# A change to a kernel

A Trainium2 kernel in raw Bass for eight cores. Each change is traced through the code before it is run; then its result is given, and at the end why.

## The inputs

From the reference program:

~~~python
D_MODEL = 1024
BATCH = 16
SEQ = 256
DEPTH = 4
DEC_BATCH = 4
DEC_SEQ = 1024
PAST_LEN = 256
GRID_W = 64
N_MIXERS = 2
N_DIFF_LAYERS = (DEPTH + 1) // 2
N_NA_LAYERS = DEPTH // 2
DIFF_DK = 64
DIFF_DV = 2 * DIFF_DK
DIFF_HEADS = D_MODEL // (2 * DIFF_DK)
NA_DH = 64
NA_HEADS = D_MODEL // NA_DH
NA_KH_MAX = 8
NA_KW = 16
NA_QB_W = 16
NA_KB_W = NA_QB_W + NA_KW
D_FF = 4 * D_MODEL
ROPE_BASE = 10000.0
EPS = 1e-6
NEG_INF = -1e30
def setup_inputs(seed: int = 0) -> dict:
    key = jax.random.key(seed)
    ks = jax.random.split(key, 40)
    def nrm(k, shape, scale=1.0):
        return jax.random.normal(k, shape, jnp.float32) * scale
    D = D_MODEL
    return {
        "x_prompt": nrm(ks[0], (BATCH, SEQ, D)),
        "x_sample": nrm(ks[1], (DEC_BATCH, DEC_SEQ, D)),
        "cache_diff_k": nrm(ks[2], (DEC_BATCH, N_DIFF_LAYERS, PAST_LEN, DIFF_HEADS, 2 * DIFF_DK)),
        "cache_diff_v": nrm(ks[3], (DEC_BATCH, N_DIFF_LAYERS, PAST_LEN, DIFF_HEADS, DIFF_DV)),
        "cache_na_k": nrm(ks[4], (DEC_BATCH, N_NA_LAYERS, PAST_LEN, NA_HEADS, NA_DH)),
        "cache_na_v": nrm(ks[5], (DEC_BATCH, N_NA_LAYERS, PAST_LEN, NA_HEADS, NA_DH)),
        "c": nrm(ks[6], (DEC_BATCH, D)),
        "c_ctx": nrm(ks[7], (D,)),
        "w_ada": nrm(ks[8], (DEPTH, D, 6 * D), 0.5 * D ** -0.5),
        "b_ada": nrm(ks[9], (DEPTH, 6 * D), 0.01),
        "norm_mix_g": 1.0 + nrm(ks[10], (DEPTH, D), 0.02),
        "norm_mlp_g": 1.0 + nrm(ks[11], (DEPTH, D), 0.02),
        "w_fc1": nrm(ks[12], (DEPTH, D, D_FF), D ** -0.5),
        "w_fc2": nrm(ks[13], (DEPTH, D_FF, D), D_FF ** -0.5),
        "w_qkv_diff": nrm(ks[14], (N_DIFF_LAYERS, D, 3 * D), D ** -0.5),
        "w_o_diff": nrm(ks[15], (N_DIFF_LAYERS, DIFF_HEADS * DIFF_DV, D), (DIFF_HEADS * DIFF_DV) ** -0.5),
        "q_norm_diff_g": 1.0 + nrm(ks[16], (N_DIFF_LAYERS, DIFF_DK), 0.02),
        "k_norm_diff_g": 1.0 + nrm(ks[17], (N_DIFF_LAYERS, DIFF_DK), 0.02),
        "lambda_q1": nrm(ks[18], (N_DIFF_LAYERS, DIFF_DK), 0.1),
        "lambda_k1": nrm(ks[19], (N_DIFF_LAYERS, DIFF_DK), 0.1),
        "lambda_q2": nrm(ks[20], (N_DIFF_LAYERS, DIFF_DK), 0.1),
        "lambda_k2": nrm(ks[21], (N_DIFF_LAYERS, DIFF_DK), 0.1),
        "subln_g": 1.0 + nrm(ks[22], (N_DIFF_LAYERS, DIFF_DV), 0.02),
        "w_qkv_na": nrm(ks[23], (N_NA_LAYERS, D, 3 * D), D ** -0.5),
        "w_o_na": nrm(ks[24], (N_NA_LAYERS, NA_HEADS * NA_DH, D), (NA_HEADS * NA_DH) ** -0.5),
        "q_norm_na_g": 1.0 + nrm(ks[25], (N_NA_LAYERS, NA_DH), 0.02),
        "k_norm_na_g": 1.0 + nrm(ks[26], (N_NA_LAYERS, NA_DH), 0.02),
        "rel_bias_na": nrm(ks[27], (N_NA_LAYERS, NA_HEADS, 2 * NA_KH_MAX - 1, 2 * NA_KW - 1), 0.1),
    }
~~~

## The kernel

This version passes the check below. Parts that the changes do not touch are left out, as marked.

~~~python
import math
from contextlib import ExitStack
import numpy as np
import concourse.bass as bass
import concourse.mybir as mybir
from concourse.bass_utils import run_bass_kernel_spmd
F32 = mybir.dt.float32
BF16 = mybir.dt.bfloat16
AF = mybir.ActivationFunctionType
ALU = mybir.AluOpType
AX = mybir.AxisListType
D = 1024
NT = 1024
DEPTH = 4
L_CTX = 256
EPS = 1e-6
MASKED = -30000.0
N_CORES = 8
NS = 4
def is_na(l):
    return l % 2 == 1
def spread(groups, extra):
    out = []
    for i, g in enumerate(groups):
        out += g + extra.get(i, [])
    return out
def late_norm(l, w, start):
    got = {start: [("nsq", l, w, 7, 1), ("nrs", l, w, 1)]}
    for i in range(4):
        got[start + 1 + i] = [("nap", l, w, 2 * i, 1), ("nap", l, w, 2 * i + 1, 1)]
    return got
def proj_order(l):
    groups, back = [], []
# ... lines 34 to 56 left out
    extra = late_norm(l, 0, 0) if l > 0 else {0: [("nrs", l, 0, 1)], **{
        1 + i: [("nap", l, 0, 2 * i, 1), ("nap", l, 0, 2 * i + 1, 1)] for i in range(4)}}
    if is_na(l):
        extra[43] = [("vex", l)]
        tail.append(("vxm", l))
    return [("ones", l)] + spread(groups, extra) + tail
def diff_order(l):
    ada = [("ada", 0, s) for s in range(4, 12)] + [("ada", 1, s) for s in range(4)] if l == 0 else \
        [("ada", l + 1, s) for s in range(12)]
    tiles = [(u, kb) for u in range(16) for kb in range(10)]
    out = [("ds", l) + tiles[0], ("ds", l) + tiles[1]]
    for n, (u, kb) in enumerate(tiles):
        if n + 2 < len(tiles):
            out.append(("ds", l) + tiles[n + 2])
        out.append(("dv", l, u, kb))
        if kb == 1 and u < len(ada):
            out.append(ada[u])
        if u > 0 and kb in (1, 3, 6):
            out.append(("de", l, u - 1, {1: 1, 3: 2, 6: 3}[kb]))
        if kb == 9:
            out.append(("de", l, u, 0))
    return out, [[("de", l, 15, 1)], [("de", l, 15, 2)], [("de", l, 15, 3)]]
def na_order(l):
# ... lines 80 to 86 left out
    for n, it in enumerate(stream):
        if n + 3 < len(stream):
            out.append(stream[n + 3])
        if it[0] == "ns":
            out.append(("nv",) + it[1:])
            if it[3] == 4:
                out.append(("ne", l, it[2]))
                if it[2] + 4 < 16:
                    out.append(("bt", l, it[2] + 4))
    return [("bt", l, 2), ("bt", l, 3)] + out, [[("nt", l, 15)]]
def o_order(l, late):
    groups = [[("o", l, m, hf)] for hf in range(2) for m in range(8)]
    extra = {}
    for i, items in enumerate(late):
        extra[i] = list(items)
    for n in range(16):
        m, hf = n % 8, n // 8
        if (m, hf) != (7, 1):
            extra[n + 2 if n < 14 else 15] = extra.get(n + 2 if n < 14 else 15, []) + [("nsq", l, 1, m, hf)]
    extra[9] = extra[9] + [("nrs", l, 1, 0)]
    for i in range(4):
        extra[10 + i] = extra[10 + i] + [("nap", l, 1, 2 * i, 0), ("nap", l, 1, 2 * i + 1, 0)]
    return [("modd", l, 1)] + spread(groups, extra)
F2_ORDER = [(m, hf) for m in range(6) for hf in range(2)] + [(6, 0), (7, 0), (6, 1), (7, 1)]
def mlp_order(l):
    pairs = [(s, hf) for s in (0, 1) for hf in (0,)] + [(s, 1) for s in (0, 1)]
    pairs += [(s, hf) for s in range(2, 8) for hf in range(2)]
    groups = [[("f1", l, 4 * s + m4, hf)] for s, hf in pairs for m4 in range(4)]
    extra = late_norm(l, 1, 0)
    ada = {0: [("ada", 1, s) for s in range(4, 12)], 1: [("ada", 2, s) for s in range(12)]}.get(l, [])
    cut = len(ada) // 2
    for i, it in enumerate(ada[:cut]):
        extra[20 + 7 * i] = [it]
    out = spread(groups, extra)
    late_modd = [("modd", l + 1, 0)] if l + 1 < DEPTH else []
    if l + 1 < DEPTH and is_na(l + 1):
        out += [("bt", l + 1, u) for u in range(2)]
    elif l + 1 < DEPTH:
        out.append(("tab", l + 1))
    for g, (m, hf) in enumerate(F2_ORDER):
        for q in range(4):
            out.append(("f2", l, m, hf, q))
            if l + 1 < DEPTH and q == 1 and g > 0:
                pm, phf = F2_ORDER[g - 1]
                out.append(("nsq", l + 1, 0, pm, phf))
                if (pm, phf) == (7, 0):
                    out += late_modd
                    out.append(("nrs", l + 1, 0, 0))
                    out += [("nap", l + 1, 0, c, 0) for c in range(8)]
            if l + 1 == DEPTH and q == 3:
                out.append(("y", m, hf))
        if g % 2 == 1 and cut + g // 2 < len(ada):
            out.append(ada[cut + g // 2])
    return out
def whole_order():
    out = [("ada", 0, s) for s in range(4)]
    out += [("nsq", 0, 0, c, hf) for hf in range(2) for c in range(8)]
    out += [("modd", 0, 0), ("nrs", 0, 0, 0)] + [("nap", 0, 0, c, 0) for c in range(8)] + [("tab", 0)]
    for l in range(DEPTH):
        out += proj_order(l)
        att, late = na_order(l) if is_na(l) else diff_order(l)
        out += att + o_order(l, late) + mlp_order(l)
    return with_loads(out)
def slab_key(it):
    kind = it[0]
# ... lines 152 to 165 left out
    first, last = {}, {}
    for n, it in enumerate(order):
# ... lines 168 to 174 left out
    for n, it in enumerate(order):
# ... lines 176 to 181 left out
NA_PARTS = {
# ... lines 183 to 188 left out
def build_program():
    nc = bass.Bass("TRN2", target_bir_lowering=False)
    order = whole_order()
    seen, nth, at = {}, {}, {}
    for n, it in enumerate(order):
        nth[it] = seen.get(it[0], 0)
        seen[it[0]] = nth[it] + 1
        at[it] = n
    last_use = {}
    for it in order:
# ... lines 199 to 201 left out
    for n, it in enumerate(order):
# ... lines 203 to 217 left out
    stream_na = {}
    for l in (1, 3):
        for it in order:
            if it[0] in ("ns", "nt") and it[1] == l:
                stream_na[it] = sum(1 for k in stream_na if k[1] == l)
    na_slot = {(it[1], n): it for it, n in stream_na.items()}
    def count(kind, it):
        return sum(1 for k in order[:at[it]] if k[0] == kind)
    kth = {}
    for it in order:
        if it[0] == "qf" and it[2] == 1:
            kth[it[1:]] = len(kth)
    def f2_n(l, m, hf):
        return 16 * l + F2_ORDER.index((m, hf))
    def diff_nth(it):
        return nth[it] - 32 * (it[1] // 2)
    ada_before = {it: count("ada", it) for it in order if it[0] in ("modd", "qk", "qn", "v", "de")}
    ot_before = {it: sum(1 for k in order[:at[it]] if k[0] == "de" and k[3] == 3) for it in order if it[0] == "ada"}
    CONST_SP, CONST_POOL = 16 * 8, 16 * 5
    def din(name, shape):
        return nc.dram_tensor(name, list(shape), F32, kind="ExternalInput").ap()
    def dout(name, shape):
        return nc.dram_tensor(name, list(shape), F32, kind="ExternalOutput").ap()
# ... lines 241 to 263 left out
    bias_d = din("bias", (2, 16, 128, 2048))
    y_d = dout("y", (128, 8, NT))
    nk_d = dout("nk", (DEPTH, 8, 128, NT))
    nv_d = dout("nv", (DEPTH, NT, D))
    es = ExitStack()
    with es:
        def sb(name, shape, dt):
            return es.enter_context(nc.sbuf_tensor(name, list(shape), dt))
        def sem(name):
            return es.enter_context(nc.semaphore(name))
        xT = sb("xT_sb", (128, 8, NT), F32)
# ... lines 275 to 286 left out
        PT = [work[:, 27136 + i * 1024:27136 + (i + 1) * 1024] for i in range(6)]
        PT32 = [work32[:, 13568 + i * 512:13568 + (i + 1) * 512] for i in range(6)]
        t1, t2, kst = PT32[0:2], PT32[2:4], PT32[4:6]
        qO = sb("qO", (128, 8, NT), BF16)
# ... lines 291 to 294 left out
        bt = [tabs[:, 0:2048], tabs[:, 2048:4096], hT32[:, 0:2048], hT32[:, 2048:4096]]
        bt = [b.rearrange("p (h n) -> p h n", h=2) for b in bt]
        tw = [sb("tw%d" % i, (128, 512), F32) for i in range(2)]
        twb = [t.bitcast(BF16) for t in tw]
        vst = [sb("vst%d" % i, (128, 512), F32) for i in range(2)]
        rs = [sb("rs%d" % i, (128, 512), F32) for i in range(2)]
        xs = [sb("xs%d" % i, (128, 512), F32) for i in range(2)]
        xsb = [t.bitcast(BF16) for t in xs]
# ... lines 303 to 306 left out
        rsn_osb = sb("rsn_osb", (128, 1040), F32)
        rsn = [rsn_osb[:, 0:512], rsn_osb[:, 512:1024]]
        osb = rsn_osb.rearrange("p (a n) -> p a n", a=8)
        modT = sb("modT", (128, DEPTH, 48), F32)
        modv = sb("modv", (128, DEPTH, 16), F32)
        badaT = sb("badaT", (128, DEPTH * 48), F32)
        gnorm = sb("gnorm", (128, DEPTH * 16), F32)
# ... lines 314 to 332 left out
        ps = es.enter_context(nc.psum_tensor("ps", [128, 4096], F32))
# ... lines 334 to 344 left out
        v_mm, v_act, v_bf, v_st = sem("v_mm"), sem("v_act"), sem("v_bf"), [sem("v_st0"), sem("v_st1")]
        vex_ld, vex_ok, bt_ld = sem("vex_ld"), sem("vex_ok"), [sem("bt_ld%d" % i) for i in range(4)]
        sd_mm, ex_d, av_d, ed_c, ed_u, ed_s, ed_t, ed_q, ed_ss, ed_ln, ed_rs, ed_on, ed_tr, ot_d = [
            sem(k) for k in ("sd_mm", "ex_d", "av_d", "ed_c", "ed_u", "ed_s", "ed_t", "ed_q", "ed_ss", "ed_ln", "ed_rs",
                             "ed_on", "ed_tr", "ot_d")]
        sn_mm, add_n, ex_n, av_n, en_rz, en_on, en_tr, ot_n = [
            sem(k) for k in ("sn_mm", "add_n", "ex_n", "av_n", "en_rz", "en_on", "en_tr", "ot_n")]
        o_mm, o_dve = sem("o_mm"), sem("o_dve")
        f1_mm, f1_relu, f1_sq, f2_mm, f2_dve = [sem(k) for k in ("f1_mm", "f1_relu", "f1_sq", "f2_mm", "f2_dve")]
        y_st = sem("y_st")
        def half(hf):
            return slice(hf * 512, (hf + 1) * 512)
        def bank(b):
            return ps[:, b * 512:(b + 1) * 512]
        def acc_d(a):
            return ps[:, (4 + a // 3) * 512 + (a % 3) * 130:(4 + a // 3) * 512 + (a % 3) * 130 + 129]
        def accs_d(b):
            na = (3, 3, 2)[b]
            return ps[:, (4 + b) * 512:(4 + b) * 512 + na * 130].rearrange("p (a n) -> p a n", n=130)[:, :, 0:129]
        def nsq_slot(it):
            return nsb[nth[it] % 4]
        def slab(it):
            return slabs[slab_buf[slab_key(it)]]
        def ring_bank(it):
            n = ring_a[it] - a_layer[it[1]]
            return (0, 1, 2, 3, 6, 7)[n % 6] if is_na(it[1]) else n % 4
        block = es.enter_context(nc.Block())
        @block.sync
        def sync_program(e):
# ... lines 374 to 381 left out
            e.dma_start(out=flag[:], in_=flag1_d).then_inc(const_sp, 16)
            e.dma_start(out=xT[:, :, half(1)], in_=x_d[:, :, half(1)]).then_inc(x_ld[1], 16)
            for it in order:
                kind, n = it[0], nth[it]
                if kind == "tab":
                    if n >= 1:
                        e.wait_ge(add_n, 48)
                    e.dma_start(out=tab[0], in_=cos_d).then_inc(tab_ld, 16)
                    e.dma_start(out=tab[1], in_=sin_d).then_inc(tab_ld, 16)
                elif kind == "bt":
# ... lines 392 to 397 left out
                        e.wait_ge(v_mm, 16 * (l + 1))
                    else:
                        e.wait_ge(add_n, 3 * (16 * (l // 2) + u - 3))
                    e.dma_start(out=bt[u % 4], in_=bias_d[l // 2, u].rearrange("p (h n) -> p h n", h=2)) \
                        .then_inc(bt_ld[u % 4], 16)
                elif kind == "v":
                    l, s, t = it[1:]
                    e.wait_ge(v_act, n + 1)
                    e.dma_start(out=nv_d[l][t * 128:(t + 1) * 128, half(s)], in_=vst[n % 2][:]) \
                        .then_inc(v_st[n % 2], 16)
                elif kind == "qf" and it[2] == 1:
                    l, X, c, hf = it[1:]
# ... lines 410 to 412 left out
                elif kind == "vex":
                    l = it[1]
                    e.wait_ge(v_bf, 16 * (l + 1))
                    e.wait_ge(ones_ok, l + 1)
                    for h in range(2):
# ... lines 418 to 421 left out
                elif kind == "y":
                    m, hf = it[1:]
                    e.wait_ge(f2_dve, f2_n(DEPTH - 1, m, hf) + 1)
                    e.dma_start(out=y_d[:, m, half(hf)], in_=xT[:, m, half(hf)]).then_inc(y_st, 16)
            e.wait_ge(v_st[0], 16 * 8 * DEPTH)
            e.wait_ge(v_st[1], 16 * 8 * DEPTH)
# ... lines 428 to 431 left out
        def pool_program(e):
# ... lines 433 to 449 left out
            for it in order:
# ... lines 451 to 508 left out
                elif kind == "de" and it[3] == 1:
                    U = 16 * (it[1] // 2) + it[2]
# ... lines 511 to 515 left out
        def pe_program(e):
            def ring_free(it):
# ... lines 518 to 532 left out
                else:
                    e.wait_ge(q_t1, diff_nth(old) + 1)
            e.wait_ge(const_sp, CONST_SP)
            e.wait_ge(const_pool, CONST_POOL)
            e.wait_ge(lam_p, 4)
            e.matmul(ps[:, 7 * 512:7 * 512 + 4], onesf[:, :], lamp[:, :], start=True, stop=True).then_inc(lam_mm, 1)
            for it in order:
                kind, n = it[0], nth[it]
# ... lines 541 to 543 left out
                if kind == "ada":
# ... lines 545 to 549 left out
                        e.wait_ge(ada_ok, n)
                    if ot_before[it]:
                        e.wait_ge(ot_d, ot_before[it])
                    for m in range(4):
                        for kc in range(8):
                            ins = e.matmul(ps[:, b * 512 + m:b * 512 + m + 1],
                                           slab(it)[:, kc * 512 + m * 128:kc * 512 + (m + 1) * 128],
                                           scb[:, kc:kc + 1], start=kc == 0, stop=kc == 7)
                    ins.then_inc(ada_mm, 1)
                elif kind == "nsq":
                    l, w, c, hf = it[1:]
                    if w == 1 and c == 0 and hf == 0:
                        if is_na(l):
                            e.wait_ge(ot_n, 16 * (l // 2 + 1))
                        else:
                            e.wait_ge(ed_c, 48 * (l // 2 + 1))
# ... lines 566 to 597 left out
                            ._wait_ge(q_cp, r + 1).then_inc(q_ro, 1)
                elif kind == "ds":
                    l, u, kb = it[1:]
                    c, hq = u // 2, u % 2
                    if n % 160 == 0:
                        e.wait_ge(q_t1, 32 * (l // 2 + 1))
                        e.wait_ge(v_act, 16 * (l + 1))
                        e.wait_ge(att_ld, 48 * (l + 1))
                    if kb == 0:
                        e.wait_ge(q_fin, nth["qf", l, 0, c, hq] + 1)
                    if kb in (0, 4) and hq == 0:
                        e.wait_ge(k_bf, kth[l, 1, c, kb // 4] + 1)
                    if n >= 2:
                        e.wait_ge(ex_d, n - 1)
# ... lines 612 to 616 left out
                    ins.then_inc(sd_mm, 1)
                elif kind == "dv":
                    l, u, kb = it[1:]
                    c, hq = u // 2, u % 2
                    U = 16 * (l // 2) + u
                    if n % 160 == 0:
                        e.wait_ge(v_bf, 16 * (l + 1))
                        e.wait_ge(ones_ok, l + 1)
                        e.wait_ge(q_ln, 32 * (l + 1))
                        e.wait_ge(q_t2, 32 * (l // 2 + 1))
                    e.wait_ge(ex_d, n + 1)
                    for a in range(8):
# ... lines 629 to 632 left out
                        V = V1d if own else Vsd
# ... lines 634 to 637 left out
                elif kind == "de" and it[3] == 3:
                    l, u = it[1:3]
                    U = 16 * (l // 2) + u
                    if U >= 1:
                        e.wait_ge(ot_d, U)
                    e.wait_ge(ada_ok, ada_before[it])
                    e.wait_ge(ed_on, U + 1)
                    for qb in range(4):
                        ins = e.matmul(ps[:, 7 * 512 + qb * 128:7 * 512 + (qb + 1) * 128],
                                       twb[U % 2][:, qb * 128:(qb + 1) * 128], identb[:], start=True, stop=True)
                    ins.then_inc(ed_tr, 1)
                elif kind == "ns":
                    l, u, k = it[1:]
                    c, h = u // 2, u % 2
                    R = stream_na[it]
                    if R == 0:
                        e.wait_ge(q_fin, 32 * (l + 1))
                        e.wait_ge(v_act, 16 * (l + 1))
                        e.wait_ge(att_ld, 48 * (l + 1))
                        e.wait_ge(k_bf, 16 * (l + 1))
                    if R >= 3:
                        old = na_slot[l, R - 3]
                        if old[0] == "ns":
                            e.wait_ge(ex_n, nth[old] + 1)
                        else:
                            e.wait_ge(ot_n, nth[old] + 1)
                    ex0 = 64 if h == 0 else 0
                    for p in range(2):
                        rows = slice(64 * p, 64 * p + 64)
                        o0 = (2 * (R % 3) + p) * 512
# ... lines 668 to 676 left out
                        else:
# ... lines 678 to 682 left out
                            ins = e.matmul(ps[:, o0 + mo:o0 + mo + 384], kg, q2[:, (k - 3) * 128:(k - 3) * 128 + 384],
                                           start=True, stop=True)
                    ins.then_inc(sn_mm, 1)
                elif kind == "nv":
                    l, u, k = it[1:]
                    c, h = u // 2, u % 2
                    U = 16 * (l // 2) + u
                    if n % 80 == 0:
                        e.wait_ge(v_bf, 16 * (l + 1))
                        e.wait_ge(ones_ok, l + 1)
                    if n % 80 == 3:
                        e.wait_ge(vex_ok, l // 2 + 1)
                    e.wait_ge(ex_n, n + 1)
                    for p in range(2):
                        if k == 0 and U >= 1:
                            e.wait_ge(en_on, U)
                        parts = [(qb, 128 * qb, 128, "c", False) for qb in range(4)] if k < 2 else NA_PARTS[k]
                        for qb, col, w, blk, every in parts:
                            if blk == "c":
                                V = Vsn[:, k, 2 * c + p, 0:65]
                            elif blk == "ex":
                                V = Vsn[:, 2 + h, 2 * c + p, 0:65]
                            elif every:
                                V = V1n[:, 4 * h + int(blk[1]), 2 * c + p, 0:65]
                            else:
                                V = Vsn[:, 3 + 2 * h + int(blk[1]), 2 * c + p, 0:65]
# ... lines 709 to 714 left out
                elif kind == "nt":
                    l, u = it[1:]
                    U = 16 * (l // 2) + u
                    R = stream_na[it]
                    if R >= 3:
                        e.wait_ge(ex_n, nth[na_slot[l, R - 3]] + 1)
                    e.wait_ge(en_on, U + 1)
                    for qb in range(4):
                        o0 = 2 * (R % 3) * 512 + qb * 128
                        ins = e.matmul(ps[:, o0:o0 + 128], twb[U % 2][:, qb * 128:(qb + 1) * 128], identb[:],
                                       start=True, stop=True)
                    ins.then_inc(en_tr, 1)
                elif kind == "o":
                    l, m, hf = it[1:]
                    if n % 16 < 4:
                        if is_na(l):
                            e.wait_ge(ex_n, 80 * (l // 2 + 1))
                            e.wait_ge(ot_n, 16 * (l // 2) + 15)
                        else:
                            e.wait_ge(ex_d, 160 * (l // 2 + 1))
                    else:
                        e.wait_ge(o_dve, n - 3)
                    for kc in range(8):
                        if m == 0:
                            e.wait_ge(ot_n if is_na(l) else ot_d, 16 * (l // 2) + 2 * kc + hf + 1)
                        ins = e.matmul(bank(n % 4), slab(it)[:, kc * 512 + (m % 4) * 128:kc * 512 + (m % 4) * 128 + 128],
                                       qO[:, kc, half(hf)], start=kc == 0, stop=kc == 7)
                    ins.then_inc(o_mm, 1)
                elif kind == "f1":
                    l, f, hf = it[1:]
                    if n % 64 < 4:
                        e.wait_ge(o_dve, 16 * l + 12 + n % 4 + 1)
                    else:
                        e.wait_ge(f1_relu, n - 3)
                    for kc in range(8):
                        if f == 0:
                            e.wait_ge(n_h, nth["nap", l, 1, kc, hf] + 1)
                        ins = e.matmul(bank(n % 4), slab(it)[:, kc * 512 + (f % 4) * 128:kc * 512 + (f % 4) * 128 + 128],
                                       h3[:, kc, half(hf)], start=kc == 0, stop=kc == 7)
# ... lines 754 to 770 left out
        def act_program(e):
# ... lines 772 to 774 left out
            for it in order:
# ... lines 776 to 802 left out
                elif kind == "qk":
                    l, X, c, hf = it[1:]
                    b = bank(ring_bank(it))
                    if n >= 2:
                        e.wait_ge(q_bo, n - 1)
                    e.activation(out=sqb[n % 2], in_=b, func=AF.Square)._wait_ge(q_mm, n + 1).then_inc(q_sq, 1)
                    if not is_na(l):
                        r = diff_nth(it)
                        if r >= 2:
                            e.wait_ge(q_ro, r - 1)
                        e.activation(out=tqb[r % 2], in_=b, func=AF.Copy).then_inc(q_cp, 1)
                elif kind == "qn":
                    if n >= 2:
# ... lines 816 to 820 left out
                elif kind == "v":
                    if n >= 2:
                        e.wait_ge(v_bf, n - 1)
                        e.wait_ge(v_st[n % 2], 16 * (n // 2))
                    e.activation(out=vst[n % 2][:], in_=bank(ring_bank(it)), func=AF.Copy) \
                        ._wait_ge(v_mm, n + 1).then_inc(v_act, 1)
                elif kind == "ds":
                    l, u, kb = it[1:]
# ... lines 829 to 837 left out
                elif kind == "de" and it[3] == 2:
                    U = 16 * (it[1] // 2) + it[2]
# ... lines 840 to 843 left out
                elif kind == "ns":
                    l, u, k = it[1:]
                    R = stream_na[it]
# ... lines 847 to 849 left out
                        e.wait_ge(k_st[n % 80 - 4], 16 * 8 * (l + 1))
                    if n >= 6:
                        e.wait_ge(av_n, n - 5)
                    if k >= 2:
                        e.wait_ge(add_n, 3 * (16 * (l // 2) + u) + k - 1)
                    e.activation(out=PT[n % 80 % 6], in_=ps[:, 1024 * (R % 3):1024 * (R % 3) + 1024], func=AF.Exp) \
                        ._wait_ge(sn_mm, n + 1).then_inc(ex_n, 1)
                elif kind == "f1":
                    if n >= 4:
                        e.wait_ge(f1_sq, n - 3)
# ... lines 860 to 862 left out
        def dve_program(e):
# ... lines 864 to 877 left out
            for it in order:
# ... lines 879 to 947 left out
                        ._wait_ge(vex_ld, 16 * 8 * (l // 2 + 1)).then_inc(vex_ok, 1)
                elif kind == "de":
                    l, u, part = it[1:]
                    c, hq = u // 2, u % 2
                    i = l // 2
                    U = 16 * i + u
                    rz, ss, o = erz[U % 2], ess[U % 2], rs[U % 2]
# ... lines 955 to 976 left out
                    elif part == 1:
                        e.tensor_reduce(out=ss[:, 0:4], in_=xs[1].rearrange("p (b n) -> p b n", b=4), axis=AX.X,
                                        op=ALU.add)._wait_ge(ed_q, U + 1).then_inc(ed_ss, 1)
                    elif part == 2:
                        if u == 0:
# ... lines 982 to 988 left out
                    else:
                        e.tensor_scalar(qO[:, c, half(hq)], bank(7), subg2[:, i:i + 1], None, op0=ALU.mult) \
                            ._wait_ge(ed_tr, U + 1).then_inc(ot_d, 1)
                elif kind == "ns" and it[3] >= 2:
                    l, u, k = it[1:]
                    R = stream_na[it]
                    cols = {2: slice(256, 768), 3: slice(0, 512), 4: slice(512, 1024)}[k]
                    S2 = ps[:, 1024 * (R % 3):1024 * (R % 3) + 1024].rearrange("p (h n) -> p h n", h=2)
                    e.wait_ge(bt_ld[u % 4], 16 * (4 * (l // 2) + u // 4 + 1))
                    e.tensor_tensor(out=S2, in0=S2, in1=bt[u % 4][:, :, cols], op=ALU.add) \
                        ._wait_ge(sn_mm, n + 1).then_inc(add_n, 1)
                elif kind == "ne":
                    l, u = it[1:]
                    U = 16 * (l // 2) + u
# ... lines 1003 to 1006 left out
                    if U >= 2:
                        e.wait_ge(en_tr, U - 1)
                        e.wait_ge(en_on, U - 1)
                    O = ps[:, 3072:4096].rearrange("p (h n) -> p h n", h=2)[:, :, 0:264]
                    O = O.rearrange("p h (b n) -> p h b n", n=66)
                    rz4 = rz.rearrange("p (h b) -> p h b", h=2)
                    e.reciprocal(out=rz4, in_=O[:, :, :, 64]).then_inc(en_rz, 1)
                    e.tensor_tensor(out=twb[U % 2][:, 0:512].rearrange("p (b h e) -> p h b e", b=4, h=2),
                                    in0=O[:, :, :, 0:64], in1=rz4.unsqueeze(3).to_broadcast([128, 2, 4, 64]),
                                    op=ALU.mult)._wait_ge(en_rz, U + 1).then_inc(en_on, 1)
                elif kind == "nt":
                    l, u = it[1:]
                    U = 16 * (l // 2) + u
                    e.tensor_copy(out=qO[:, u // 2, half(u % 2)], in_=bank(2 * (stream_na[it] % 3))) \
                        ._wait_ge(en_tr, U + 1).then_inc(ot_n, 1)
                elif kind == "o":
                    l, m, hf = it[1:]
                    e.scalar_tensor_tensor(out=xT[:, m, half(hf)], in0=bank(n % 4), scalar=modT[:, l, 16 + m:17 + m],
                                           in1=xT[:, m, half(hf)], op0=ALU.mult, op1=ALU.add) \
                        ._wait_ge(o_mm, n + 1).then_inc(o_dve, 1)
                elif kind == "f1":
                    l, f, hf = it[1:]
# ... lines 1029 to 1053 left out
def _token_order():
    half, g, b, r, e = np.meshgrid(np.arange(2), np.arange(4), np.arange(4), np.arange(4), np.arange(8),
                                   indexing="ij")
    return ((4 * g + r) * 64 + 32 * half + 8 * b + e).reshape(-1)
def _rope_tables(tokens):
    n_freq = 16
    freqs = (np.float32(10000.0) ** (-np.arange(n_freq, dtype=np.float32) / np.float32(n_freq))).astype(np.float32)
    ang_row = (tokens // 64).astype(np.float32)[None, :] * freqs[:, None]
    ang_col = (tokens % 64).astype(np.float32)[None, :] * freqs[:, None]
    ang = np.zeros((128, NT), np.float32)
    for p in range(128):
        d = p % 64
        ang[p] = ang_row[d % 16] if d < 32 else ang_col[d % 16]
    return np.cos(ang).astype(np.float32), np.sin(ang).astype(np.float32)
# ... lines 1068 to 1072 left out
    for half in range(2):
# ... lines 1074 to 1102 left out
_NC_CACHE = {}
def kernel(x_prompt, x_sample, cache_diff_k, cache_diff_v, cache_na_k, cache_na_v, c, c_ctx,
# ... lines 1105 to 1111 left out
    def col_t(v, ncol):
        return np.asarray(v, np.float32).reshape(ncol, 128).T
    def slabs_of(w, n):
        w = np.asarray(w, np.float32)
        k, m = w.shape[0] // 128, w.shape[1] // n
        return w.reshape(k, 128, n, m).transpose(2, 1, 0, 3).reshape(n, 128, k * m)
# ... lines 1118 to 1147 left out
    def chunks_t(x):
        return f(x.T.reshape(8, 128, NT).transpose(1, 0, 2))
# ... lines 1150 to 1172 left out
    R = res.results
    def tokens_of(y):
        return y.transpose(2, 1, 0).reshape(NT, D)
# ... lines 1176 to 1179 left out
    def gather(per_core, H):
        out = np.concatenate([a.reshape(2, 4, 256, D).transpose(1, 0, 2, 3) for a in per_core], axis=0)
        return np.ascontiguousarray(out.reshape(16, 2, 256, H, D // H)).astype(np.float32)
# ... lines 1183 to 1187 left out
~~~

## The check

Each version is built for the chip and then run in the instruction-level simulator with its race detector on. The run must end, and the outputs must be finite and agree with the reference within bounds. A version can fail by a data race, a semaphore race, a deadlock, NaN or inf, wrong values, a read of memory that it has not written, or a refusal by the build. The simulator fills memory that was never written with NaN and refuses most reads of bytes that still belong to an earlier tile.

## Change 1, to the kernel above

~~~diff
--- before.py
+++ after.py
@@ -60,6 +60,7 @@
         extra[43] = [("vex", l)]
         tail.append(("vxm", l))
     return [("ones", l)] + spread(groups, extra) + tail
+O_EARLY = (5, 6)
 def diff_order(l):
     ada = [("ada", 0, s) for s in range(4, 12)] + [("ada", 1, s) for s in range(4)] if l == 0 else \
         [("ada", l + 1, s) for s in range(12)]
@@ -73,6 +74,8 @@
             out.append(ada[u])
         if u > 0 and kb in (1, 3, 6):
             out.append(("de", l, u - 1, {1: 1, 3: 2, 6: 3}[kb]))
+        if kb == 8 and 9 <= u < 9 + O_EARLY[0]:
+            out.append(("o", l, u - 9, 0))
         if kb == 9:
             out.append(("de", l, u, 0))
     return out, [[("de", l, 15, 1)], [("de", l, 15, 2)], [("de", l, 15, 3)]]
@@ -87,6 +90,8 @@
     for n, it in enumerate(stream):
         if n + 3 < len(stream):
             out.append(stream[n + 3])
+            if out[-1][0] == "nt" and 8 <= out[-1][2] < 8 + O_EARLY[1]:
+                out.append(("o", l, out[-1][2] - 8, 0))
         if it[0] == "ns":
             out.append(("nv",) + it[1:])
             if it[3] == 4:
@@ -94,19 +99,28 @@
                 if it[2] + 4 < 16:
                     out.append(("bt", l, it[2] + 4))
     return [("bt", l, 2), ("bt", l, 3)] + out, [[("nt", l, 15)]]
+def o_rest(l):
+    return [(m, 0) for m in range(O_EARLY[l % 2], 8)] + [(m, 1) for m in range(8)]
 def o_order(l, late):
-    groups = [[("o", l, m, hf)] for hf in range(2) for m in range(8)]
-    extra = {}
-    for i, items in enumerate(late):
-        extra[i] = list(items)
-    for n in range(16):
-        m, hf = n % 8, n // 8
-        if (m, hf) != (7, 1):
-            extra[n + 2 if n < 14 else 15] = extra.get(n + 2 if n < 14 else 15, []) + [("nsq", l, 1, m, hf)]
-    extra[9] = extra[9] + [("nrs", l, 1, 0)]
+    groups = [[("o", l, m, hf)] for m, hf in o_rest(l)]
+    first = len(groups) - 8
+    extra = {i: [] for i in range(len(groups))}
+    head = [("modd", l, 1)]
+    if len(late) == 3:
+        head += late[0]
+        extra[0] += late[1]
+        extra[first - 1] += late[2]
+    else:
+        extra[first - 1] += late[0]
+    at = first - 2 + l % 2
+    for m in range(8):
+        extra[at + m // 2].append(("nsq", l, 1, m, 0))
+    extra[at + 3].append(("nrs", l, 1, 0))
     for i in range(4):
-        extra[10 + i] = extra[10 + i] + [("nap", l, 1, 2 * i, 0), ("nap", l, 1, 2 * i + 1, 0)]
-    return [("modd", l, 1)] + spread(groups, extra)
+        extra[at + 4 + i] += [("nap", l, 1, 2 * i, 0), ("nap", l, 1, 2 * i + 1, 0)]
+    for m in range(7):
+        extra[first + m + 1].append(("nsq", l, 1, m, 1))
+    return head + spread(groups, extra)
 F2_ORDER = [(m, hf) for m in range(6) for hf in range(2)] + [(6, 0), (7, 0), (6, 1), (7, 1)]
 def mlp_order(l):
     pairs = [(s, hf) for s in (0, 1) for hf in (0,)] + [(s, 1) for s in (0, 1)]
@@ -221,18 +235,27 @@
             if it[0] in ("ns", "nt") and it[1] == l:
                 stream_na[it] = sum(1 for k in stream_na if k[1] == l)
     na_slot = {(it[1], n): it for it, n in stream_na.items()}
+    n_of_t = [nth[it] for it in order if it[0] == "ns" and it[3] >= 2]
     def count(kind, it):
         return sum(1 for k in order[:at[it]] if k[0] == kind)
     kth = {}
     for it in order:
         if it[0] == "qf" and it[2] == 1:
             kth[it[1:]] = len(kth)
+    def o_bank(it):
+        l, m, hf = it[1:]
+        if (m, hf) in o_rest(l):
+            return o_rest(l).index((m, hf)) % 4
+        return 2 * (stream_na["nt", l, m + 8] % 3) + 1 if is_na(l) else 7
+    def o_last(l, b):
+        return 16 * l + max(16 - len(o_rest(l)) + j + 1 for j in range(len(o_rest(l))) if j % 4 == b)
     def f2_n(l, m, hf):
         return 16 * l + F2_ORDER.index((m, hf))
     def diff_nth(it):
         return nth[it] - 32 * (it[1] // 2)
     ada_before = {it: count("ada", it) for it in order if it[0] in ("modd", "qk", "qn", "v", "de")}
     ot_before = {it: sum(1 for k in order[:at[it]] if k[0] == "de" and k[3] == 3) for it in order if it[0] == "ada"}
+    o_before = {it: count("o", it) for it in order if it[0] in ("ada", "de")}
     CONST_SP, CONST_POOL = 16 * 8, 16 * 5
     def din(name, shape):
         return nc.dram_tensor(name, list(shape), F32, kind="ExternalInput").ap()
@@ -296,7 +319,8 @@
         bt = [b.rearrange("p (h n) -> p h n", h=2) for b in bt]
         tw = [sb("tw%d" % i, (128, 512), F32) for i in range(2)]
         twb = [t.bitcast(BF16) for t in tw]
-        vst = [sb("vst%d" % i, (128, 512), F32) for i in range(2)]
+        vst2 = sb("vst2", (128, 1024), F32)
+        vst = [vst2[:, 0:512], vst2[:, 512:1024]]
         rs = [sb("rs%d" % i, (128, 512), F32) for i in range(2)]
         xs = [sb("xs%d" % i, (128, 512), F32) for i in range(2)]
         xsb = [t.bitcast(BF16) for t in xs]
@@ -307,6 +331,7 @@
         rsn_osb = sb("rsn_osb", (128, 1040), F32)
         rsn = [rsn_osb[:, 0:512], rsn_osb[:, 512:1024]]
         osb = rsn_osb.rearrange("p (a n) -> p a n", a=8)
+        sbias = [b.rearrange("p (h n) -> p h n", h=2) for b in (rsn_osb[:, 0:1024], vst2[:, :])]
         modT = sb("modT", (128, DEPTH, 48), F32)
         modv = sb("modv", (128, DEPTH, 16), F32)
         badaT = sb("badaT", (128, DEPTH * 48), F32)
@@ -398,12 +423,12 @@
                         e.wait_ge(v_mm, 16 * (l + 1))
                     else:
                         e.wait_ge(add_n, 3 * (16 * (l // 2) + u - 3))
-                    e.dma_start(out=bt[u % 4], in_=bias_d[l // 2, u].rearrange("p (h n) -> p h n", h=2)) \
+                    e.dma_start(out=bt[u % 4], in_=bias_d[l // 2, 2 * (u % 8) + u // 8].rearrange("p (h n) -> p h n", h=2)) \
                         .then_inc(bt_ld[u % 4], 16)
                 elif kind == "v":
                     l, s, t = it[1:]
                     e.wait_ge(v_act, n + 1)
-                    e.dma_start(out=nv_d[l][t * 128:(t + 1) * 128, half(s)], in_=vst[n % 2][:]) \
+                    e.dma_start(out=nv_d[l][t * 128:(t + 1) * 128, half(s)], in_=vst[n % 2]) \
                         .then_inc(v_st[n % 2], 16)
                 elif kind == "qf" and it[2] == 1:
                     l, X, c, hf = it[1:]
@@ -550,6 +575,8 @@
                         e.wait_ge(ada_ok, n)
                     if ot_before[it]:
                         e.wait_ge(ot_d, ot_before[it])
+                    if o_before[it]:
+                        e.wait_ge(o_dve, o_before[it])
                     for m in range(4):
                         for kc in range(8):
                             ins = e.matmul(ps[:, b * 512 + m:b * 512 + m + 1],
@@ -598,7 +625,7 @@
                             ._wait_ge(q_cp, r + 1).then_inc(q_ro, 1)
                 elif kind == "ds":
                     l, u, kb = it[1:]
-                    c, hq = u // 2, u % 2
+                    c, hq = u % 8, u // 8
                     if n % 160 == 0:
                         e.wait_ge(q_t1, 32 * (l // 2 + 1))
                         e.wait_ge(v_act, 16 * (l + 1))
@@ -617,7 +644,7 @@
                     ins.then_inc(sd_mm, 1)
                 elif kind == "dv":
                     l, u, kb = it[1:]
-                    c, hq = u // 2, u % 2
+                    c, hq = u % 8, u // 8
                     U = 16 * (l // 2) + u
                     if n % 160 == 0:
                         e.wait_ge(v_bf, 16 * (l + 1))
@@ -641,6 +668,8 @@
                     if U >= 1:
                         e.wait_ge(ot_d, U)
                     e.wait_ge(ada_ok, ada_before[it])
+                    if o_before[it]:
+                        e.wait_ge(o_dve, o_before[it])
                     e.wait_ge(ed_on, U + 1)
                     for qb in range(4):
                         ins = e.matmul(ps[:, 7 * 512 + qb * 128:7 * 512 + (qb + 1) * 128],
@@ -648,7 +677,7 @@
                     ins.then_inc(ed_tr, 1)
                 elif kind == "ns":
                     l, u, k = it[1:]
-                    c, h = u // 2, u % 2
+                    c, h = u % 8, u // 8
                     R = stream_na[it]
                     if R == 0:
                         e.wait_ge(q_fin, 32 * (l + 1))
@@ -657,10 +686,14 @@
                         e.wait_ge(k_bf, 16 * (l + 1))
                     if R >= 3:
                         old = na_slot[l, R - 3]
-                        if old[0] == "ns":
+                        if old[0] == "ns" and old[3] < 2:
                             e.wait_ge(ex_n, nth[old] + 1)
+                        elif old[0] == "ns":
+                            e.wait_ge(add_n, 48 * (l // 2) + 3 * old[2] + old[3] - 1)
                         else:
                             e.wait_ge(ot_n, nth[old] + 1)
+                            if 8 <= old[2] < 8 + O_EARLY[1]:
+                                e.wait_ge(o_dve, nth["o", l, old[2] - 8, 0] + 1)
                     ex0 = 64 if h == 0 else 0
                     for p in range(2):
                         rows = slice(64 * p, 64 * p + 64)
@@ -685,7 +718,7 @@
                     ins.then_inc(sn_mm, 1)
                 elif kind == "nv":
                     l, u, k = it[1:]
-                    c, h = u // 2, u % 2
+                    c, h = u % 8, u // 8
                     U = 16 * (l // 2) + u
                     if n % 80 == 0:
                         e.wait_ge(v_bf, 16 * (l + 1))
@@ -717,7 +750,11 @@
                     U = 16 * (l // 2) + u
                     R = stream_na[it]
                     if R >= 3:
-                        e.wait_ge(ex_n, nth[na_slot[l, R - 3]] + 1)
+                        old = na_slot[l, R - 3]
+                        if old[3] < 2:
+                            e.wait_ge(ex_n, nth[old] + 1)
+                        else:
+                            e.wait_ge(add_n, 48 * (l // 2) + 3 * old[2] + old[3] - 1)
                     e.wait_ge(en_on, U + 1)
                     for qb in range(4):
                         o0 = 2 * (R % 3) * 512 + qb * 128
@@ -726,24 +763,29 @@
                     ins.then_inc(en_tr, 1)
                 elif kind == "o":
                     l, m, hf = it[1:]
-                    if n % 16 < 4:
+                    if (m, hf) not in o_rest(l):
+                        if not is_na(l):
+                            e.wait_ge(ot_d, 16 * (l // 2) + 9 + m)
+                    elif o_rest(l).index((m, hf)) < 4:
                         if is_na(l):
                             e.wait_ge(ex_n, 80 * (l // 2 + 1))
+                            e.wait_ge(add_n, 48 * (l // 2 + 1))
                             e.wait_ge(ot_n, 16 * (l // 2) + 15)
                         else:
                             e.wait_ge(ex_d, 160 * (l // 2 + 1))
+                        e.wait_ge(o_dve, 16 * l + O_EARLY[l % 2])
                     else:
                         e.wait_ge(o_dve, n - 3)
                     for kc in range(8):
                         if m == 0:
-                            e.wait_ge(ot_n if is_na(l) else ot_d, 16 * (l // 2) + 2 * kc + hf + 1)
-                        ins = e.matmul(bank(n % 4), slab(it)[:, kc * 512 + (m % 4) * 128:kc * 512 + (m % 4) * 128 + 128],
+                            e.wait_ge(ot_n if is_na(l) else ot_d, 16 * (l // 2) + 8 * hf + kc + 1)
+                        ins = e.matmul(bank(o_bank(it)), slab(it)[:, kc * 512 + (m % 4) * 128:kc * 512 + (m % 4) * 128 + 128],
                                        qO[:, kc, half(hf)], start=kc == 0, stop=kc == 7)
                     ins.then_inc(o_mm, 1)
                 elif kind == "f1":
                     l, f, hf = it[1:]
                     if n % 64 < 4:
-                        e.wait_ge(o_dve, 16 * l + 12 + n % 4 + 1)
+                        e.wait_ge(o_dve, o_last(l, n % 4))
                     else:
                         e.wait_ge(f1_relu, n - 3)
                     for kc in range(8):
@@ -822,7 +864,7 @@
                     if n >= 2:
                         e.wait_ge(v_bf, n - 1)
                         e.wait_ge(v_st[n % 2], 16 * (n // 2))
-                    e.activation(out=vst[n % 2][:], in_=bank(ring_bank(it)), func=AF.Copy) \
+                    e.activation(out=vst[n % 2], in_=bank(ring_bank(it)), func=AF.Copy) \
                         ._wait_ge(v_mm, n + 1).then_inc(v_act, 1)
                 elif kind == "ds":
                     l, u, kb = it[1:]
@@ -850,10 +892,18 @@
                         e.wait_ge(k_st[n % 80 - 4], 16 * 8 * (l + 1))
                     if n >= 6:
                         e.wait_ge(av_n, n - 5)
-                    if k >= 2:
-                        e.wait_ge(add_n, 3 * (16 * (l // 2) + u) + k - 1)
-                    e.activation(out=PT[n % 80 % 6], in_=ps[:, 1024 * (R % 3):1024 * (R % 3) + 1024], func=AF.Exp) \
-                        ._wait_ge(sn_mm, n + 1).then_inc(ex_n, 1)
+                    if k < 2:
+                        e.activation(out=PT[n % 80 % 6], in_=ps[:, 1024 * (R % 3):1024 * (R % 3) + 1024], func=AF.Exp) \
+                            ._wait_ge(sn_mm, n + 1).then_inc(ex_n, 1)
+                    else:
+                        t = 48 * (l // 2) + 3 * u + k - 2
+                        e.activation(out=PT[n % 80 % 6].rearrange("p (h n) -> p h n", h=2), in_=sbias[t % 2], func=AF.Exp) \
+                            ._wait_ge(add_n, t + 1).then_inc(ex_n, 1)
+                elif kind == "nt" and it[2] >= 8:
+                    l, u = it[1:]
+                    U = 16 * (l // 2) + u
+                    e.activation(out=qO[:, u % 8, half(u // 8)], in_=bank(2 * (stream_na[it] % 3)), func=AF.Copy) \
+                        ._wait_ge(en_tr, U + 1).then_inc(ot_n, 1)
                 elif kind == "f1":
                     if n >= 4:
                         e.wait_ge(f1_sq, n - 3)
@@ -948,7 +998,7 @@
                         ._wait_ge(vex_ld, 16 * 8 * (l // 2 + 1)).then_inc(vex_ok, 1)
                 elif kind == "de":
                     l, u, part = it[1:]
-                    c, hq = u // 2, u % 2
+                    c, hq = u % 8, u // 8
                     i = l // 2
                     U = 16 * i + u
                     rz, ss, o = erz[U % 2], ess[U % 2], rs[U % 2]
@@ -994,8 +1044,15 @@
                     R = stream_na[it]
                     cols = {2: slice(256, 768), 3: slice(0, 512), 4: slice(512, 1024)}[k]
                     S2 = ps[:, 1024 * (R % 3):1024 * (R % 3) + 1024].rearrange("p (h n) -> p h n", h=2)
+                    t = 48 * (l // 2) + 3 * u + k - 2
+                    if t % 48 == 0:
+                        e.wait_ge(v_bf, 16 * (l + 1))
+                        e.wait_ge(v_st[0], 16 * 8 * (l + 1))
+                        e.wait_ge(v_st[1], 16 * 8 * (l + 1))
+                    if t % 48 >= 2:
+                        e.wait_ge(ex_n, n_of_t[t - 2] + 1)
                     e.wait_ge(bt_ld[u % 4], 16 * (4 * (l // 2) + u // 4 + 1))
-                    e.tensor_tensor(out=S2, in0=S2, in1=bt[u % 4][:, :, cols], op=ALU.add) \
+                    e.tensor_tensor(out=sbias[t % 2], in0=S2, in1=bt[u % 4][:, :, cols], op=ALU.add) \
                         ._wait_ge(sn_mm, n + 1).then_inc(add_n, 1)
                 elif kind == "ne":
                     l, u = it[1:]
@@ -1014,14 +1071,14 @@
                     e.tensor_tensor(out=twb[U % 2][:, 0:512].rearrange("p (b h e) -> p h b e", b=4, h=2),
                                     in0=O[:, :, :, 0:64], in1=rz4.unsqueeze(3).to_broadcast([128, 2, 4, 64]),
                                     op=ALU.mult)._wait_ge(en_rz, U + 1).then_inc(en_on, 1)
-                elif kind == "nt":
+                elif kind == "nt" and it[2] < 8:
                     l, u = it[1:]
                     U = 16 * (l // 2) + u
-                    e.tensor_copy(out=qO[:, u // 2, half(u % 2)], in_=bank(2 * (stream_na[it] % 3))) \
+                    e.tensor_copy(out=qO[:, u % 8, half(u // 8)], in_=bank(2 * (stream_na[it] % 3))) \
                         ._wait_ge(en_tr, U + 1).then_inc(ot_n, 1)
                 elif kind == "o":
                     l, m, hf = it[1:]
-                    e.scalar_tensor_tensor(out=xT[:, m, half(hf)], in0=bank(n % 4), scalar=modT[:, l, 16 + m:17 + m],
+                    e.scalar_tensor_tensor(out=xT[:, m, half(hf)], in0=bank(o_bank(it)), scalar=modT[:, l, 16 + m:17 + m],
                                            in1=xT[:, m, half(hf)], op0=ALU.mult, op1=ALU.add) \
                         ._wait_ge(o_mm, n + 1).then_inc(o_dve, 1)
                 elif kind == "f1":
~~~

### Trace

1. The hunks, in order.
- `O_EARLY = (5, 6)`; `diff_order` emits ("o", l, u-9, 0) at kb 8 of u = 9..13.
- `na_order` emits ("o", l, u-8, 0) straight after nt u = 8..13.
- `o_rest` and `o_order`: 11 remaining groups (diff) or 10 (NA); nsq, nrs, nap and late de/nt are re-placed.
- `n_of_t`, `o_bank`, `o_last`, `o_before` are new tables.
- `vst` becomes two views of `vst2`; `sbias` is `rsn_osb[:, 0:1024]` and all of `vst2`.
- The bias DMA index is permuted; units map as c = u % 8, h or hq = u // 8.
- PE: ada, de 3, ns, nt, o and f1 waits change.
- ACT: exp for k >= 2 reads `sbias`; nt with u >= 8 moves here.
- DVE: the add writes `sbias`; nt keeps u < 8; o reads `bank(o_bank(it))`.

2. Unit permutation. The old unit 2c+h is now u = c + 8h. The bias index `2 * (u % 8) + u // 8` gives 2c+h: u = 9 gives 3, which is c 1, h 1; u = 15 gives 15. PE ds, dv, ns, nv and the copies into qO all use the new pair. In ds, `if kb in (0, 4) and hq == 0` now covers u = 0..7, hence c = 0..7; u >= 8 follows on the same queue. The q wait names c and hq through `nth`. Closed on the printed lines.

3. Order within o. Early items are m = 0..4 or 0..5 at hf 0, and `o_rest` continues with m upward and then hf 1. The count n is still 16l + 8hf + m, so any o_dve count built from it keeps its meaning.

4. Does the early diff o collide in bank 7? For u = 9, m = 0: de(8, 3) is emitted at kb 6, waits ada_ok, and ends in ot_d = 16i+9. The o at kb 8 waits `16 * (l // 2) + 9 + m` = 16i+9. For u = 13, m = 4 both are 16i+13. The next writers, ada at kb 1 and de 3 at kb 6, wait `o_dve, o_before[it]`. de(15, 3) counts 5 early plus groups 0..2, so 16l+8, and those DVE items precede it. Input: m = 0 waits ot_d up to 16i+8, all of half 0. Its gate is columns 16+m, ada slices 4 and 5; in layer 0 those run at u = 0, 1, and de 3 on PE has waited ada_ok before the o. Ordered.

5. Early NA o. `2 * (stream_na[...] % 3) + 1` is the odd bank of the nt slot. The nt ahead on PE waited for slot R-3: ex_n for k < 2, otherwise add_n. The next tenant R+3 finds `old[0] == "nt"` and waits both ot_n and o_dve, with `nth[...] + 1` for u = 8..13. ACT reads the even bank while PE writes and DVE reads the odd one, so banks differ. The Trainium skill's PSUM page makes bank x quadrant the collision unit, so this is safe.

6. In nt, can `old[3]` meet a three-element nt tuple? The stream has 80 + 16 = 96 slots, so nt 15 has R = 95 and looks at 92. Whether 92 is ns or nt 14 depends on the interleave in `na_order`, which is partly left out. Since ns(15, 4) and nt 15 end the stream, only nt 14 exactly three slots earlier would fail. The printed lines do not show that, so no fault is drawn from it.

7. ot_n now has two incrementers, DVE for u < 8 and ACT for u >= 8. Can ACT's ninth increment meet a wait for eight before DVE's eighth? The ns three slots after nt 7 waits `ot_n >= 16i+8` on PE. nt 8 is about six slots after nt 7, so PE passed that wait before issuing it, and ACT waits en_tr 16i+9. In the other direction, nsq c = 0 waits ot_n 16(i+1) before layer 3's DVE increments. No mixed meeting.

8. sbias rotation. t = 0, 1 have no exp wait; t = 2 waits `n_of_t[0] + 1`, the exp of (u 0, k 2); t = 47 waits t = 45. ACT waits add_n t+1, for t = 47 that is 48. The index 48i+3u+k-2 runs without gaps. PE's reuse count `48 * (l // 2) + 3 * old[2] + old[3] - 1` is t+1, correct because DVE, not ACT, now empties the slot. Dropping sn_mm from ACT is covered: the add carries it.

9. Aliases. vst2 at t % 48 = 0: waits v_bf 16(l+1) and both v_st at 128(l+1); 16 v items a layer put 8 on each semaphore at 16 apiece, so the DMAs have read it. At the end, PE waits ex_n 80(i+1) before `o_rest`, and nsq, nrs follow PE work, so rsn is rewritten only after the last exp. hT32 tables: `add_n, 48 * (l // 2 + 1)` on PE precedes the naps.

10. Operands. sbias[t%2], S2 and `bt[...][:, :, cols]` are all [128, 2, 512] fp32; DVE has one PSUM input, the permitted maximum. PT rearranges 1024 columns into 2 x 512. ACT Copy from PSUM to bf16 SBUF is legal. vst2 occupies the same bytes as the two old tiles.

11. o_order by hand. Diff: first 3, at 1. de(15,1) is in the head, de(15,2) in extra 0, nsq m 0,1 in extra 1, de(15,3) in extra 2, before (0,1) at group 3, whose kc 7 needs ot_d 16. nsq m 6,7 and nrs sit in extra 4, after o(7,0) at group 2; naps in 5..8; nsq hf 1 in 4..10. NA: first 2, at 1; nt 15 lands in extra 1 before its nsq and before (0,1); hf 1 nsq ends at 9 of 10 groups. nsq now precedes de(15,3); its printed wait is ed_c, the accumulators, and the definition of nsb is left out.

12. Banks in `o_rest`. Indices 0..3 wait for ex_d or ex_n, add_n, ot_n 16i+15, and all early o. nt 15 uses bank 2*(95%3) = 4, outside 0..3. Later ones wait n-3, the o four back. o_last for diff gives 14, 15, 16, 13 over 16l; NA gives 15, 16, 13, 14; each is the bank's last o.

13. Could it hang? Each new wait names an item earlier in the one global order: exp t-2, early o before R+3, o before de 3. ACT's nt follows ne through PE's nt, which waits `en_on`, and `en_tr`. Slab residency with o slabs live earlier lies in left-out `with_loads` and `slab_free`.

14. Weighing: no fault follows from the printed lines. The riskiest new access is DVE's add into sbias over live exp input, closed by `e.wait_ge(ex_n, n_of_t[t - 2] + 1)`. Remaining doubt sits in the left-out stream and slab code. The forecast is a pass.

Verdict before the run: it passes the check (chance of passing: 80 in 100).

### Result

The version passed the check. It also gave the right result on a Trainium2 chip.

## Why change 1 passed

A near version deadlocked:

~~~text
DeadlockException: Deadlock detected!
simulate(): machine quiescent with 10 timeline(s) still parked — deadlock:
  Core 0: PE waits for ACT, ACT waits for PE.
  Core 0: PE is stuck at I-8112 (EventSemaphore, just before kernel.py:592): ot_n (Sem172) is 15 and must be >= 16. ACT I-19371 (Activation, kernel.py:904) would add 1, but ACT is stuck at it; 16 more instructions would add to it.
  Core 0: ACT is stuck at I-19371 (Activation, kernel.py:904): en_tr (Sem171) is 15 and must be >= 16. PE I-8133 (Matmult, kernel.py:760) would add 1, but comes 21 instructions after I-8112, where PE is stuck; 16 more instructions would add to it.
[cut]
~~~

From that version to this one:

~~~diff
--- before.py
+++ after.py
@@ -113,9 +113,10 @@
     else:
         extra[first - 1] += late[0]
+    at = first - 2 + l % 2
     for m in range(8):
-        extra[first - 2 + m // 2].append(("nsq", l, 1, m, 0))
-    extra[first + 1].append(("nrs", l, 1, 0))
+        extra[at + m // 2].append(("nsq", l, 1, m, 0))
+    extra[at + 3].append(("nrs", l, 1, 0))
     for i in range(4):
-        extra[first + 2 + i] += [("nap", l, 1, 2 * i, 0), ("nap", l, 1, 2 * i + 1, 0)]
+        extra[at + 4 + i] += [("nap", l, 1, 2 * i, 0), ("nap", l, 1, 2 * i + 1, 0)]
     for m in range(7):
         extra[first + m + 1].append(("nsq", l, 1, m, 1))
~~~

The easiest place to break was the order on PE after the NA attention. In `nsq`, `if w == 1 and c == 0 and hf == 0` makes PE execute `e.wait_ge(ot_n, 16 * (l // 2 + 1))`. Unit 15's increment comes from ACT's `nt` copy, which needs `en_tr` from PE's own `nt` matmuls. So `("nt", l, 15)` must stand before that `nsq` in the one order that every engine walks.

For NA, `o_rest` has 10 groups, so `first` is 2 and `extra[first - 1] += late[0]` puts `nt` 15 in `extra[1]`. `at = first - 2 + l % 2` is 1, and the `nsq` items for m 0 and 1 are appended behind it in the same list. Group 2, `(0, 1)`, needs all 16 units and follows.

The near version used `first - 2`, which is 0. The message fits: PE is stuck with `ot_n` at 15, needing 16; ACT I-19371 needs `en_tr` 16; the matmul I-8133 that would add it comes 21 instructions after PE's I-8112. Needing 16 means layer 1, and the 16 further adders fit layer 3. In differential layers `l % 2` is 0, the placement is the same in both versions, and the wait names `ed_c`.

The deciding rule, that one engine's stream cannot pass its own wait, comes from the code and message.

The trace in hindsight. The forecast was right. Step 11 decided it: "nt 15 lands in extra 1 before its nsq"; step 7 had named the `ot_n` wait.

Step 6 is too narrow in "only nt 14": `old[3]` fails for any `nt` u three slots after `nt` u-1, not just at R = 95. The build's success settles that doubt.

Step 9 is false in "f1/proj work in between has PE waits on ex_n": the printed waits of `f1` name `o_dve` or `f1_relu` and, for f 0, `n_h` per chunk, and the projections have none on `ex_n` either; `ex_n` stands in the `o` branch.

Step 7's "about six slots" and step 6's stream end rest on left-out `na_order`; steps 9, 11 and 13 leave the `rsn` link, `nsb` and slab doubts, which the pass settles for the simulator and one right chip run supports.

To carry over. When work is moved earlier in an order that all engines share, check for each layer type that every semaphore wait on an engine comes after that engine's own instruction that the awaited increment depends on, directly or through another engine.
